# A change to a kernel

A Trainium2 kernel in raw Bass. Each change is traced through the code before it is run; then its result is given, and at the end why.

## The inputs

From the reference program:

~~~python
D_MODEL = 1024
BATCH = 1
SEQ = 256
DEPTH = 1
CHUNK = 64
N_META = 16
Q_BLOCK = 128
HEAD_DIM = 64
ROPE_DIM = HEAD_DIM // 4
ROPE_THETA = 500000.0
SB_HEADS = 8
DSA_HEADS = 8
KV_LATENT = 128
NOPE_DIM = HEAD_DIM - ROPE_DIM
IDX_HEADS = 8
IDX_DIM = 64
TOPK_MAX = 256
N_GROUPS = 4
EXP_PER_GROUP = 8
N_EXPERTS = N_GROUPS * EXP_PER_GROUP
TOP_E = 2
D_EXPERT = 512
EXPERT_BLOCK = 128
NORM_EPS = 1e-6
SB_W = SB_HEADS * HEAD_DIM
DSA_W = DSA_HEADS * HEAD_DIM
SPLITS = (SB_W, SB_W, SB_W, DSA_W, KV_LATENT, ROPE_DIM, IDX_HEADS * IDX_DIM, IDX_DIM, IDX_HEADS, D_MODEL, D_MODEL)
IN_WIDTH = 3 * SB_W + DSA_W + KV_LATENT + ROPE_DIM + IDX_HEADS * IDX_DIM + IDX_DIM + IDX_HEADS + 2 * D_MODEL
DEPTH_2 = 2
PAD = Q_BLOCK - N_META
N_A_LAYERS = DEPTH_2 // 2
N_B_LAYERS = DEPTH_2 - N_A_LAYERS
RMS_EPS = 1e-6
GN_EPS = 1e-5
ROPE_THETA_2 = 10000.0
MASK_VALUE = -1e30
RET_HEADS = 4
RET_QK_DIM = D_MODEL // RET_HEADS
RET_V_DIM = 2 * D_MODEL // RET_HEADS
MLA_HEADS = 8
def setup_inputs(seed=0):
    out = dict(first_inputs(seed))
    for name, value in second_inputs(seed + 1).items():
        if name != "x":
            out[name + "_2"] = value
    return out
def setup_inputs(seed=0):
    import zlib
    import numpy as np
    out = dict(_drawn_inputs(seed))
    spreads = {}
    factors = {'norm_ffn_g': 2.832,
     'b_group': 8.0,
     'b_router': 6.598,
     'norm_mix_g_2': 4.588,
     'norm_ffn_g_2': 4.977,
     'ret_gn_g_2': 8.0,
     'mla_norm_kv_g_2': 8.0,
     'mla_kv_a_norm_g_2': 8.0,
     'mla_q_a_norm_g_2': 8.0,
     'final_g_2': 2.786}
    for name, (base, spread) in spreads.items():
        noise = np.random.default_rng([zlib.crc32(name.encode()), seed]).standard_normal(out[name].shape)
        drawn = base * np.exp(spread * noise) if base else spread * noise
        out[name] = __import__('jax').numpy.asarray(drawn.astype(out[name].dtype))
    for name, factor in factors.items():
        out[name] = (out[name] * factor).astype(out[name].dtype)
    return out
~~~

## The kernel

This version passes the check below. Parts that the changes do not touch are left out, as marked.

~~~python
from contextlib import ExitStack
import numpy as np
import concourse.bass as bass
from concourse import mybir
F32 = mybir.dt.float32
F32R = mybir.dt.float32r
I32 = mybir.dt.int32
ALU = mybir.AluOpType
ACT = mybir.ActivationFunctionType
AX = mybir.AxisListType
P = 128
D = 1024
META = 16
SEQ = 256
T = META + SEQ
CHUNK = 64
KB = D // P
# ... lines 18 to 21 left out
NG, EPG = 4, 8
NE = NG * EPG
# ... lines 24 to 28 left out
ITEMS = NE + OVER
# ... lines 30 to 55 left out
FIRST_SLAB = {}
for _n, (_name, _b) in enumerate(SLABS):
    FIRST_SLAB.setdefault(_name, _n)
N_FIRST = FIRST_SLAB["ret_qk"]
# ... lines 60 to 100 left out
def program(nc, a, out):
# ... lines 102 to 106 left out
    WH = [place(f"wh{i}", [4096], base0 + 49152 + 16384 * i, F32R) for i in range(2)]
    WL = [place(f"wl{i}", [4096], base0 + 81920 + 16384 * i, F32R) for i in range(2)]
    RAWX = place("raw_x", [4096], base0 + 81920 + 16384)
# ... lines 110 to 115 left out
    H, ident, ones, rot, cosw, sinw, gains, rs = fixed.values()
# ... lines 117 to 121 left out
    def wl_of(n):
        return WL[n % 2] if n < N_FIRST else WL[(n + 1) % 2]
    def region(name, shape, off, dt=F32):
        assert R0 + off + 4 * int(np.prod(shape)) <= top, (name, R0 + off + 4 * int(np.prod(shape)) - top)
        return place(name, shape, R0 + off, dt)
    XPT += [region("expert_w6", [4096], 0), place("expert_w7", [4096], base0 + 98304),
            region("expert_w8", [4096], 55680)]
    B = 4 * T
    UH = region("UH", [KB, T], 0, F32R)
    UL = region("UL", [KB, T], 8 * B, F32R)
# ... lines 132 to 175 left out
    PERM = region("PERM", [NT, 2 * WIN], 17280)
# ... lines 177 to 184 left out
    DIAG = region("DIAG", [NT, 4, P], 29056)
# ... lines 186 to 198 left out
    TBL = region("TBL", [ITEMS + 1], ro, I32)
# ... lines 200 to 210 left out
    ST = [region(f"ST{i}", [3, T], 3264 * i) for i in range(2)]
    RO = [region("RO_even", [4, T], 6528), region("RO_odd", [4, T], 17408)]
    RSQ = [region("RSQ_even", [4, T], 10880), region("RSQ_odd", [4, T], 26112)]
    GRS = region("GRS", [T], 15232)
    RHI = region("RHI", [16, T], 59392, F32R)
    RLO = [region(f"RLO{h}", [4, T], 34816 + 6144 * h, F32R) for h in range(RH)]
# ... lines 217 to 227 stand in the diff
    NSQ = region("NSQ", [2, T], 77632)
    NACC = region("NACC", [T], 79808)
    ACC = region("ACC", [T], 80896)
    ACCQ = region("ACCQ", [T], 76544)
    RQS = region("RQS", [T], 82752)
    TH = region("TH", [FB, T], 17408, F32R)
# ... lines 234 to 260 left out
    with ExitStack() as ctx:
        def sem(name):
            return ctx.enter_context(nc.semaphore(name))
        PS = ctx.enter_context(nc.psum_tensor("PS", [P, 8, 512], F32))
        raw_full = [sem(f"raw_full{i}") for i in range(3)]
        lo_first = sem("lo_first")
        hi_done = sem("hi_done")
        lo_done = sem("lo_done")
        unit_done = sem("unit_done")
        freed = {"act": sem("freed_act"), "dve": sem("freed_dve")}
        act_step, dve_step, pool_step = sem("act_step"), sem("dve_step"), sem("pool_step")
        const_in, norm_in, h_in, h_in2, sb_in, bnd_in, dsa_in, moe_in, tab2_in, meta2_in, mla_in = (
            sem(x) for x in ("const_in", "norm_in", "h_in", "h_in2", "sb_in", "bnd_in", "dsa_in", "moe_in", "tab2_in", "meta2_in", "mla_in"))
        dec_in = [sem(f"dec_in{i}") for i in range(3)]
        sq_done, ssq_done, var_done, std_done, nrm_done, nhi_done, nlo_done = (
            sem(x) for x in ("sq_done", "ssq_done", "var_done", "std_done", "nrm_done", "nhi_done", "nlo_done"))
        rot_mm, rot_free, rot_done = sem("rot_mm"), sem("rot_free"), sem("rot_done")
        tt_mm, tt_done = sem("tt_mm"), sem("tt_done")
        gb_sig, sb_neg, sb_z, sb_l, sb_sp, sb_x, sb_e, sb_y, sb_yh, sb_yd = (
            sem(x) for x in ("gb_sig", "sb_neg", "sb_z", "sb_l", "sb_sp", "sb_x", "sb_e", "sb_y", "sb_yh", "sb_yd"))
        ix_mm, ix_relu, ix_used, ix_neg = sem("ix_mm"), sem("ix_relu"), sem("ix_used"), sem("ix_neg")
        kv_mm, kv_done, yb_mm, yb_done = sem("kv_mm"), sem("kv_done"), sem("yb_mm"), sem("yb_done")
        at_l, at_m, at_b, at_e, at_p, at_t, at_ca = (
            sem(x) for x in ("at_l", "at_m", "at_b", "at_e", "at_p", "at_t", "at_ca"))
        z_done, z_hi, z_lo = sem("z_done"), sem("z_hi"), sem("z_lo")
        rt_exp, rt_gd, rt_m = sem("rt_exp"), sem("rt_gd"), sem("rt_m")
        perm_done, tbl_done, ka_zero, diag_done = (
            sem(x) for x in ("perm_done", "tbl_done", "ka_zero", "diag_done"))
        xp_full = [sem(f"xp_full{i}") for i in range(9)]
        xd_done, xw_done, xh_done, xs_done, xt_done, xhid_done, xtr_done, xht_done, xy_done, xye_done, gt_done, xc_done = (
            sem(x) for x in ("xd_done", "xw_done", "xh_done", "xs_done", "xt_done", "xhid_done", "xtr_done",
                             "xht_done", "xy_done", "xye_done", "gt_done", "xc_done"))
        moe_hidden, moe_out, perm_half, dst_done, gt_half, slot_done = (
            sem(x) for x in ("moe_hidden", "moe_out", "perm_half", "dst_done", "gt_half", "slot_done"))
        rank_done, rank_free, rows_done, rows_read, xd_half, xw_half = (
            sem(x) for x in ("rank_done", "rank_free", "rows_done", "rows_read", "xd_half", "xw_half"))
# ... lines 297 to 303 stand in the diff
        rlo_last = sem("rlo_last")
        hi_piece, lo_piece = sem("hi_piece"), sem("lo_piece")
        acc_done, rs_done, col_mm, col_done, msq_done, xm_done, g2_done, h_new, f_gate, gate_t, hg_done, out_done = (
            sem(x) for x in ("acc_done", "rs_done", "col_mm", "col_done", "msq_done", "xm_done", "g2_done",
                             "h_new", "f_gate", "gate_t", "hg_done", "out_done"))
        f_sig, f_hi, f_lo = (sem(x) for x in ("f_sig", "f_hi", "f_lo"))
        stored = sem("stored")
# ... lines 311 to 315 left out
        def sbank(s):
            return PS[:, 4 + s, :]
# ... lines 318 to 324 left out
        def _(sp):
            def load(dst, src, s):
                sp.dma_start(dst, src).then_inc(s, 16)
            def slab(n):
                if n >= 3:
                    sp.wait_ge(lo_done, n - 2)
                if FIRST_SLAB["ret_v"] <= n - 3 < FIRST_SLAB["ret_gate"]:
                    sp.wait_ge(unit_done, UNIT0["rv"] + 3 * (n - 3 - FIRST_SLAB["ret_v"]) + 1)
                name, blocks = SLABS[n]
                load(raw(n)[:, 0:blocks * P], a[name][n - FIRST_SLAB[name]], raw_full[n % 3])
            load(H[:, 0:4, :], a["h_first"][:, 0:4, :], h_in)
            load(ones[:], a["c_ones"], norm_in)
            load(H[:, 4:8, :], a["h_first"][:, 4:8, :], h_in2)
            load(gains[:], a["gains"], norm_in)
            slab(0)
# ... lines 340 to 343 left out
            for n in (1, 2):
                slab(n)
# ... lines 346 to 348 left out
            for n in range(3, 11):
                slab(n)
            sp.wait_ge(rot_done, 10)
            load(BND[:], a["bound"], bnd_in)
            sp.wait_ge(unit_done, SLAB_UNITS[9])
# ... lines 354 to 356 left out
            slab(12)
            sp.wait_ge(sb_yd, PAIRS)
            slab(11)
            sp.wait_ge(yb_mm, 4)
            slab(13)
# ... lines 362 to 364 left out
            sp.wait_ge(unit_done, UNIT0["wo"])
            for name in ("RB", "DESC", "utri", "THR", "IOTA", "WRT", "EBASE", "SLOT"):
                load(small[name][:], a["m_" + name], moe_in)
            sp.wait_ge(lo_done, 12)
            load(XPT[2][:], a["w2"][1], xp_full[2])
            sp.wait_ge(lo_done, 13)
            load(XPT[0][:], a["w13"][1, 0], xp_full[0])
            sp.wait_ge(lo_done, 14)
            load(XPT[1][:], a["w13"][1, 1], xp_full[1])
            sp.wait_ge(unit_done, UNIT0["wo"] + 4)
            load(XPT[3][:], a["w13"][0, 0], xp_full[3])
            load(XPT[5][:], a["w2"][0], xp_full[5])
            sp.wait_ge(unit_done, UNIT0["wo"] + 8)
            load(XPT[4][:], a["w13"][0, 1], xp_full[4])
            sp.wait_ge(nrm_done, 16)
            load(H[:, :, 0:META], a["meta2"], meta2_in)
            load(XPT[6][:], a["w13"][2, 0], xp_full[6])
            load(XPT[7][:], a["w13"][2, 1], xp_full[7])
            sp.wait_ge(ssq_done, 2)
            load(XPT[8][:], a["w2"][2], xp_full[8])
            for e in (3, 4):
                s = e % 2
                sp.wait_ge(xh_done, e - 2)
# ... lines 388 to 393 stand in the diff
                for s in (1, 0):
                    e = sp.value_load(TBL[0:1, bass.ds(i + (2 - s), 1)], min_val=0, max_val=NE - 1)
                    sp.wait_ge(xh_done, i + (1 - s))
                    expert(e, s)
                    sp.wait_ge(xy_done, i + (1 - s))
                    load(XPT[3 * s + 2][:], a["w2"][e], xp_full[3 * s + 2])
            e = sp.value_load(TBL[0:1, bass.ds(items - 1, 1)], min_val=0, max_val=NE - 1)
            sp.wait_ge(xht_done, items)
# ... lines 402 to 415 stand in the diff
            decay(1)
            ahead = FIRST_SLAB["ret_o"] + 2
            for n in range(FIRST_SLAB["ret_gate"] + 1, ahead):
                slab(n)
            sp.wait_ge(gate_t, 16)
            decay(2)
            sp.wait_ge(st_done, 3)
            decay(3)
            for n in range(ahead, FIRST_SLAB["kv_c"]):
                slab(n)
# ... lines 426 to 428 left out
            for n in range(FIRST_SLAB["kv_c"], len(SLABS)):
                slab(n)
            for half in range(2):
                k = slice(4 * half, 4 * half + 4)
                sp.wait_ge(out_done, 4 * (half + 1))
                load(out[:, k, :], OUT[:, k, META:], stored)
            sp.wait_ge(stored, 32)
        @block.tensor
        def _(pe):
# ... lines 438 to 441 left out
            def product(g, n, at_, nk, xh, xl, ready={}, c0=0):
                bank_free(g)
                wh, wl = WH[n % 2], wl_of(n)
                for k in range(nk):
# ... lines 446 to 448 left out
                    for j, (w, x) in enumerate(((wh, xh), (wh, xl), (wl, xh))):
# ... lines 450 to 452 left out
            def slab_ready(n):
                pe.wait_ge(lo_done, n + 1)
            def token_major(g, n, nk, width, col, xh, xl, t0):
                bank_free(g)
                for k in range(nk):
                    c = k * width + col
                    for j, (x, w) in enumerate(((xh, WH[n % 2]), (xl, WH[n % 2]), (xh, wl_of(n)))):
# ... lines 460 to 462 left out
            def token_tail(g, n):
                bank_free(g)
                for k in range(KB):
                    j = k % 4
                    mm = pe.matmul(PS[32 * j:32 * j + 32, g % 4, 0:512], XT[:, k, :], raw(n)[:, 512 * k:512 * k + 512],
# ... lines 468 to 475 left out
            def norm_step(sq, k, nb, c0=0):
                summed[0] += 1
                pe.wait_ge(sq_done, summed[0])
# ... lines 479 to 484 left out
            def products_as_split(g, count, n, nk, xh, xl, parts, c0=0, before=lambda k: None):
                for u in range(count):
                    bank_free(g + u)
                wh, wl = WH[n % 2], wl_of(n)
# ... lines 489 to 500 left out
            def total(count, acc, bank, c0=0):
                pe.wait_ge(acc_done, count)
                pe.matmul(bank[:, c0:T], ones[:], acc[:, c0:], start=True, stop=True).then_inc(ssq_done, 1)
# ... lines 504 to 721 left out
            def routed(k):
# ... lines 723 to 736 left out
                pe.wait_ge(sq_done, summed[0])
# ... lines 738 to 744 left out
            for n in (12, 13):
                if n == 12:
                    slab_ready(n)
                for u in range(4):
                    m = 4 * (n - 12) + u
                    if 4 <= m < 7:
                        pe.wait_ge(lo_piece, 9 + u + 1)
# ... lines 752 to 827 left out
            def hidden(i, s, first=False):
                x, loads = buffers(i, s)
                pe.wait_ge(xht_done, i + (s + 1))
# ... lines 831 to 841 left out
                mm.then_inc(xh_done, 1)
# ... lines 843 to 846 left out
            def outputs(i, s):
                pe.wait_ge(xht_done, i + (s + 3))
                pe.wait_ge(xye_done, i + (s + 2))
# ... lines 850 to 857 left out
            def combine(i, s):
                pe.wait_ge(xye_done, i + (s + 3))
# ... lines 860 to 866 left out
            items = pe.value_load(TBL[0:1, ITEMS:ITEMS + 1], min_val=NE // 2, max_val=ITEMS // 2) * 2
# ... lines 868 to 877 left out
            pe.nop().then_inc(unit_done, 1)
# ... lines 879 to 892 left out
                outputs(i, 0)
                turned(i, 1)
                combine(i, 0)
                outputs(i, 1)
                combine(i, 1)
            expert_pair(2)
# ... lines 899 to 919 stand in the diff
                                           start=(k == 0 and j == 0), stop=(k == KB - 1 and j == 2))
                        if k == KB - 1:
                            mm.then_inc(unit_done, 1)
            def both_norms(k):
                pe.wait_ge(sq_done, 16 + k + 1)
                mm = pe.matmul(sbank(0)[:, META:T], G2[:, k, :], SQ3[:, k, META:], start=(k == 0), stop=(k == KB - 1))
                if k == KB - 1:
                    mm.then_inc(ssq_done, 1)
            pe.wait_ge(g2_done, 2)
# ... lines 929 to 952 stand in the diff
            for h in range(RH):
                slab_ready(n + h)
                if h == 0:
                    pe.wait_ge(xt_done, 1)
                token_tail(UNIT0["rv"] + 3 * h, n + h)
                for j, t0 in enumerate(TOK3[:2]):
                    token_major(UNIT0["rv"] + 3 * h + 1 + j, n + h, KB, 512, 0, *UT, t0)
            n = FIRST_SLAB["ret_gate"]
            def ret_scores(h):
                for j, (c, mk) in enumerate(KEY_COLS):
# ... lines 963 to 966 left out
                    if j == 2:
                        pe.wait_ge(rke_done, h + 1)
# ... lines 969 to 973 left out
            for h in range(4):
                slab_ready(n + h)
                if h == 3:
                    pe.wait_ge(rqk_done, 8)
# ... lines 978 to 981 left out
            def ret_out(k0, k1):
                g, n = UNIT0["rwo"], FIRST_SLAB["ret_o"]
                if k0 == 0:
                    slab_ready(n)
                    for u in range(2):
                        bank_free(g + u)
                for k in range(k0, k1):
# ... lines 989 to 993 left out
                    for u in range(2):
                        c = (16 * u + k) * P
                        for j, (w, x) in enumerate(((WH[n % 2], RHI[:, k, :]), (WH[n % 2], RLO[k // 4][:, k % 4, :]),
                                                    (wl_of(n), RHI[:, k, :]))):
# ... lines 998 to 1199 left out
            pe.wait_ge(acc_done, 49)
            pe.matmul(sbank(0)[:, META:T], ones[:], NACC[:, META:], start=True, stop=False)
            pe.wait_ge(sq_done, 16 + 50)
            pe.matmul(sbank(0)[:, META:T], ones[:], NSQ[:, 1, META:], start=False, stop=True).then_inc(ssq_done, 1)
        @block.scalar
        def _(act):
            steps = [0]
            def link(ins):
                steps[0] += 1
                ins.then_inc(act_step, 1)
                act.wait_ge(act_step, steps[0])
            def hi(n):
                act.wait_ge(raw_full[n % 3], 16 * (n // 3 + 1))
                if n >= 2:
                    act.wait_ge(unit_done, SLAB_UNITS[n - 2])
                w = SLABS[n][1] * P
                act.activation(WH[n % 2][:, 0:w], raw(n)[:, 0:w], ACT.Copy).then_inc(hi_done, 1)
# ... lines 1217 to 1220 left out
            def hi_part(n, q):
                if q == 0:
                    act.wait_ge(raw_full[n % 3], 16 * (n // 3 + 1))
                    act.wait_ge(unit_done, SLAB_UNITS[n - 2])
                w = SLABS[n][1] * P // 4
                c = slice(w * q, w * q + w)
                act.activation(WH[n % 2][:, c], raw(n)[:, c], ACT.Copy)\
                    .then_inc(hi_piece if q < 3 else hi_done, 1)
            def squares(dst, src, nb=1):
                act.activation(dst, src, ACT.Square).then_inc(sq_done, nb)
# ... lines 1231 to 1237 left out
            def scaled(dst, src, gain, k, c0=0):
                c = GAINS[gain] + k
                act.activation(dst, src, ACT.Copy, scale=gains[:, c:c + 1]).then_inc(nhi_done, 1)
            ring = [0]
            def ring_square(src, c0=0):
                j = ring[0]
                ring[0] += 1
                if j >= 2:
                    act.wait_ge(acc_done, 8 + j - 1)
                act.activation(NSQ[:, j % 2, c0:], src, ACT.Square).then_inc(sq_done, 1)
            def high(dst, src, nrm):
                act.wait_ge(nrm_done, nrm)
                act.activation(dst, src, ACT.Copy).then_inc(nhi_done, 1)
# ... lines 1251 to 1286 left out
            act.activation(SBNEG[:], SBM[:], ACT.Copy).then_inc(sb_neg, 1)
            act.activation(IDR[:], ident[:], ACT.Copy).then_inc(sb_neg, 1)
# ... lines 1289 to 1293 left out
            act.activation(WI[:], sbank(2)[:, 0:16].rearrange("p (t h) -> p t h", h=8), ACT.Copy).then_inc(tt_done, 1)
# ... lines 1295 to 1313 left out
            def sb_high(p):
                act.wait_ge(sb_y, p + 1)
                act.activation(YAH[:, p, META:], PS[:, p % 2, META:T], ACT.Copy).then_inc(sb_yh, 1)
            def expanded_keys(p, count):
                act.wait_ge(kv_mm, count)
                act.activation(KH[:, p, :], sbank(p)[:, 0:T], ACT.Copy).then_inc(kv_done, 1)
            def expanded_values(j, count):
                m = DSA_KEYS[j][1]
                act.wait_ge(kv_mm, count)
                act.activation(VH[0:m, j, :], value_bank(j)[0:m, :], ACT.Copy).then_inc(kv_done, 1)
            act.wait_ge(lo_done, 9)
# ... lines 1325 to 1345 left out
            act.wait_ge(lo_done, 11)
# ... lines 1347 to 1365 left out
            for i, (h, t) in enumerate(DSA_STEPS):
# ... lines 1367 to 1376 left out
                act.activation(pt[0:16, (3 + t) * P:(4 + t) * P], b[0:16, 2 * P:3 * P], ACT.Copy).then_inc(at_ca, 1)
# ... lines 1378 to 1381 left out
            for q in range(4):
                hi_part(12, q)
            for m in range(8):
                act.wait_ge(z_done, m + 1)
                act.activation(ZH[:, m, META:], ZT[:, m % 4, META:], ACT.Copy).then_inc(z_hi, 1)
            for q in range(4):
                hi_part(13, q)
            act.activation(small["ROOT"][:], ones[:, 0:1], ACT.Sqrt)
# ... lines 1390 to 1401 left out
            def window():
                act.activation(XW[:], sbank(0)[:, 0:2 * WIN * KB].rearrange("p (k w) -> p k w", k=KB), ACT.Copy)\
                    .then_inc(xw_done, 2)
            act.wait_ge(xd_half, 1)
            act.activation(XW[:, 0:4, :], sbank(0)[:, 0:8 * WIN].rearrange("p (k w) -> p k w", k=4), ACT.Copy)\
                .then_inc(xw_half, 1)
            act.wait_ge(xd_done, 2)
            act.activation(XW[:, 4:8, :], sbank(3)[:, 8 * WIN:16 * WIN].rearrange("p (k w) -> p k w", k=4), ACT.Copy)\
                .then_inc(xw_done, 2)
            act.wait_ge(tbl_done, 1)
            act.nop().then_inc(xye_done, 2)
            act.nop().then_inc(xht_done, 2)
            act.wait_ge(meta2_in, 16)
            act.activation(MSQ[:], H[:, :, 0:META], ACT.Square).then_inc(msq_done, 1)
            def gate(i, s):
                act.wait_ge(xh_done, i + (s + 1))
                act.activation(SG[s][:], PS[:, 5 + s, 0:P], ACT.Sigmoid).then_inc(xs_done, 1)
            def turned(i, s):
                act.wait_ge(xtr_done, i + (s + 1))
                act.activation(HT[s][:], PS[:, 5 + s, 2 * P:3 * P], ACT.Copy).then_inc(xht_done, 1)
            def outputs(i, s):
                act.wait_ge(xy_done, i + (s + 1))
                act.wait_ge(xc_done, i + (s + 1))
                act.activation(YS[s][:], PS[:, 7, 0:2 * P], ACT.Copy).then_inc(xye_done, 1)
            items = act.value_load(TBL[0:1, ITEMS:ITEMS + 1], min_val=NE // 2, max_val=ITEMS // 2) * 2
# ... lines 1427 to 1434 left out
            def expert_pair(i):
                gate(i, 0)
                gate(i, 1)
                act.wait_ge(xd_done, i + 4)
                window()
                turned(i, 0)
                outputs(i, 0)
# ... lines 1442 to 1459 stand in the diff
                hi(n + h + 2)
            act.wait_ge(col_mm, 1)
            act.activation(RCOL[:], sbank(3)[:, 0:4], ACT.Copy).then_inc(col_done, 1)
            act.wait_ge(col_done, 1)
            std(RS1, META)
            for h in range(RH):
# ... lines 1466 to 1468 left out
                hi(n + RH + h + 2)
            for s in range(4):
                for u in range(4):
                    j = 4 * s + u
                    act.wait_ge(freed["dve"], FREED[UNIT0["gate"] + j][1])
                    if j == 0:
                        act.wait_ge(rqk_done, 8)
# ... lines 1476 to 1478 left out
                hi(n + 2 * RH + s + 2)
# ... lines 1480 to 1489 left out
            for h in range(RH):
# ... lines 1491 to 1494 left out
                for v in range(4):
                    act.wait_ge(rn_done, 4 * h + v + 1)
                    act.activation(RHI[:, 4 * h + v, :], RSQ[h % 2][:, v, :], ACT.Copy).then_inc(rhi_done, 1)
            n = FIRST_SLAB["ret_o"]
            for s in range(4):
                for u in range(2):
# ... lines 1501 to 1503 left out
                    scaled(UH[:, m, :], H[:, m, :], "ffn0", m)
                    if s < 3 and u == 0:
                        hi(n + s + 2)
            def ffn(layer, c0=0):
                n = FIRST_SLAB[f"up{layer}"]
                hi(n + 1)
                std(c0=c0)
                f0 = FB * layer
                def high_hidden(p):
                    act.wait_ge(freed["dve"], FREED[UNIT0[f"up{layer}"] + 2 * p + 1][1])
                    act.activation(hidden_tiles(layer, p)[0][:, c0:], FU[p % 2][:, c0:], ACT.Copy).then_inc(f_hi, 1)
# ... lines 1515 to 1552 left out
            act.activation(RCOL[:], sbank(3)[:, 0:4], ACT.Copy).then_inc(col_done, 1)
# ... lines 1554 to 1572 left out
            for i, (h, t) in enumerate(MLA_STEPS):
# ... lines 1574 to 1579 left out
                if t == 0:
                    act.activation(pt[:, 0:P], b[:, 0:P], ACT.Copy)
                    act.activation(pt[0:16, 2 * P:3 * P], b[0:16, P:2 * P], ACT.Copy).then_inc(at_ca, 1)
                else:
                    act.activation(pt[:, 0:4 * P].rearrange("p (j q) -> p j q", j=2)[:, :, P:2 * P],
                                   b[:, 0:2 * P].rearrange("p (j q) -> p j q", j=2), ACT.Copy)
                    act.activation(pt[0:32, 4 * P:5 * P], b[0:32, 2 * P:3 * P], ACT.Copy).then_inc(at_ca, 1)
# ... lines 1587 to 1601 left out
            for s in range(8):
# ... lines 1603 to 1607 left out
                act.activation(HG[:, s, late], H[:, s, late], ACT.Copy, scale=gains[:, c:c + 1]).then_inc(hg_done, 1)
            std(c0=META)
        @block.vector
        def _(dve):
            steps = [0]
            def link(ins):
                steps[0] += 1
                ins.then_inc(dve_step, 1)
                dve.wait_ge(dve_step, steps[0])
            def lo(n):
                dve.wait_ge(hi_done, n + 1)
                w = SLABS[n][1] * P
                dve.tensor_tensor(wl_of(n)[:, 0:w], raw(n)[:, 0:w], WH[n % 2][:, 0:w].bitcast(F32),
                                  ALU.subtract).then_inc(lo_done, 1)
            pieces = [0]
            def lo_part(n, q):
                if q < 3:
                    pieces[0] += 1
                    dve.wait_ge(hi_piece, pieces[0])
                else:
                    dve.wait_ge(hi_done, n + 1)
                w = SLABS[n][1] * P // 4
                c = slice(w * q, w * q + w)
                ins = dve.tensor_tensor(wl_of(n)[:, c], raw(n)[:, c], WH[n % 2][:, c].bitcast(F32), ALU.subtract)
                ins.then_inc(lo_done if q == 3 else lo_piece, 1)
            def freeing(ins, n=1):
                ins.then_inc(freed["dve"], n)
# ... lines 1635 to 1655 left out
            def scale_of_first():
                norms[0] += 1
                dve.wait_ge(ssq_done, norms[0])
                dve.tensor_scalar(rs[:], sbank(0)[:, 0:T], 1.0 / D, EPS, ALU.mult, ALU.add).then_inc(var_done, 1)
# ... lines 1660 to 1664 left out
            dve.wait_ge(hi_done, 1)
            for u in range(4):
                c = slice(1024 * u, 1024 * u + 1024)
                dve.tensor_tensor(WL[0][:, c], RAW[0][:, c], WH[0][:, c].bitcast(F32),
                                  ALU.subtract).then_inc(lo_first if u < 3 else lo_done, 1)
# ... lines 1670 to 1676 left out
            def rotated(j, t, scratch, c0=0):
# ... lines 1678 to 1683 left out
                dve.tensor_tensor(t, t, scratch[j % 2][:, c0:], ALU.add).then_inc(rot_done, 1)
# ... lines 1685 to 1690 left out
            def sb_softplus(p):
                dve.wait_ge(sb_l, p + 1)
                dve.scalar_tensor_tensor(out=SB_L[p % 2][:], in0=PS[:, 4 + 2 * (p % 2):6 + 2 * (p % 2), 0:SBW], scalar=0.0,
                                         in1=SB_L[p % 2][:], op0=ALU.max, op1=ALU.add).then_inc(sb_sp, 1)
            def index_scores(j0, n):
                for j in range(j0, j0 + n):
# ... lines 1697 to 1700 left out
                    if h:
                        dve.wait_ge(ix_used, j)
                        dve.scalar_tensor_tensor(out=sc, in0=RL[j % 4][:, 0:nk], scalar=WI[:, t, h:h + 1], in1=sc,
                                                 op0=ALU.mult, op1=ALU.add).then_inc(ix_used, 1)
# ... lines 1705 to 1715 left out
            def key_mask(t):
# ... lines 1717 to 1720 left out
                dve.tensor_scalar(NEG[:, t, 0:nk], sc, -1.0, BIG, ALU.add, ALU.mult).then_inc(ix_neg, 1)
            def sb_out(p):
                dve.wait_ge(sb_yh, p + 1)
                dve.tensor_tensor(YAL[:, p, META:], PS[:, p % 2, META:T], YAH[:, p, META:].bitcast(F32),
                                  ALU.subtract).then_inc(sb_yd, 1)
# ... lines 1726 to 1766 left out
            def dsa_maxima(i):
# ... lines 1768 to 1773 left out
                dve.tensor_tensor_reduce(PR[i % 4][:, 0:nk], sbank(i % 4)[:, 0:nk], NEG[:, t, 0:nk], 1.0,
                                         -3.4e38, ALU.add, ALU.max, mx).then_inc(at_m, 1)
# ... lines 1776 to 1799 left out
            for m in range(8):
# ... lines 1801 to 1808 left out
                dve.tensor_tensor(ZT[:, m % 4, META:], ZT[:, m % 4, META:], GA[:, m, META:], ALU.add).then_inc(z_done, 1)
# ... lines 1810 to 1822 left out
            LG, RSC = q["LG"], q["RSC"]
            norms[0] += 1
            dve.wait_ge(ssq_done, norms[0])
            dve.tensor_scalar(RSC[:], sbank(1)[:, 72:72 + NT], 1.0 / D, EPS, ALU.mult, ALU.add).then_inc(var_done, 1)
# ... lines 1827 to 1830 left out
            for t in range(NT):
                ins = dve.scalar_tensor_tensor(out=LG[:, t, :], in0=sbank(1)[:, 36 * t:36 * t + 36], scalar=RSC[:, t:t + 1],
# ... lines 1833 to 1847 left out
            for t in range(NT):
                ins = dve.tensor_tensor(q["EM"][:, t, :].rearrange("p (g e) -> p g e", g=NG),
# ... lines 1850 to 1856 left out
            dve.tensor_tensor(q["MM"][:], q["O1"][:], q["O2"][:], ALU.add).then_inc(rt_m, 1)
            dve.tensor_tensor(q["M2"][:], q["M2"][:], q["M1"][:], ALU.subtract).then_inc(rt_exp, 1)
            CC, TA, TF, IO = q["CC"], q["TA"], q["TF"], q["IOTA"]
            DST, GATES, EBASE, CODE = q["DST"], q["GATES"], q["EBASE"], q["CODE"]
# ... lines 1861 to 1876 left out
            dve.tensor_tensor(CODE[:], CODE[:], rank, ALU.add).then_inc(rank_free, 1)
# ... lines 1878 to 1881 left out
            def window(pair):
# ... lines 1883 to 1885 left out
                for t in range(NT):
                    dve.wait_ge(perm_half, pair + (t + 1))
                    ins = dve.scalar_tensor_tensor(out=PERM[:, t, :], in0=IO[:], scalar=DST[:, 1, t:t + 1],
                                                   in1=PERM[:, t, :], op0=ALU.is_equal, op1=ALU.add)
                ins.then_inc(perm_done, 2)
            window(0)
            dve.wait_ge(rt_gd, 3)
            link(dve.tensor_reduce(q["PG"][:], q["GE"][:], AX.X, ALU.add))
            link(dve.scalar_tensor_tensor(out=GATES[:, 0, :], in0=q["M2"][:], scalar=1.0, in1=q["PG"][:],
                                          op0=ALU.add, op1=ALU.mult))
            link(dve.reciprocal(GATES[:, 0, :], GATES[:, 0, :]))
            link(dve.tensor_tensor(GATES[:, 1, :], GATES[:, 0, :], q["M2"][:], ALU.mult))
            for t in range(NT):
                for c, tile in enumerate((DST, GATES)):
                    for o in range(2):
                        ins = dve.tensor_scalar(DIAG[:, t, 2 * c + o, :], ident[:], tile[:, o, t:t + 1], None, ALU.mult)
                ins.then_inc(diag_done, 1)
            dve.wait_ge(diag_done, NT)
            dve.wait_ge(perm_done, 2)
            dve.tensor_scalar(DST[:], DST[:], -2.0 * WIN, None, ALU.add).then_inc(dst_done, 2)
# ... lines 1906 to 1910 left out
            link(dve.tensor_reduce(TF[0:1, ITEMS:ITEMS + 1], TA[0:1, 0:OVER // 2], AX.X, ALU.add))
            link(dve.tensor_scalar(TF[0:1, ITEMS:ITEMS + 1], TF[0:1, ITEMS:ITEMS + 1], float(NE // 2), None, ALU.add))
            dve.tensor_copy(TBL[0:1, :], TF[0:1, :]).then_inc(tbl_done, 1)
            dve.wait_ge(tbl_done, 1)
            dve.nop().then_inc(xc_done, 2)
            dve.nop().then_inc(slot_done, 1)
            def weights(i, s):
# ... lines 1918 to 1924 left out
                dve.tensor_scalar(q["SLOT"][:], q["SLOT"][:], float(WIN), None, ALU.add).then_inc(slot_done, 1)
                dve.tensor_tensor(GT[s][:], GT[s][:], GT2[s][:], ALU.add).then_inc(gt_done, 1)
# ... lines 1927 to 1931 left out
            items = dve.value_load(TBL[0:1, ITEMS:ITEMS + 1], min_val=NE // 2, max_val=ITEMS // 2) * 2
            def next_window(i):
# ... lines 1934 to 1937 left out
                dve.tensor_scalar(DST[:], DST[:], -2.0 * WIN, None, ALU.add).then_inc(dst_done, 2)
# ... lines 1939 to 1946 left out
            weights(0, 0)
            weights(0, 1)
            def expert_pair(i):
                next_window(i)
                weights(i, 0)
                weights(i, 1)
# ... lines 1953 to 1982 stand in the diff
            dve.tensor_scalar(rs[:, META:], sbank(0)[:, META:T], 1.0 / D, EPS * EPS, ALU.mult, ALU.add)\
                .then_inc(var_done, 1)
            root(rs)
# ... lines 1986 to 1992 stand in the diff
                    g = UNIT0["rqk"] + 4 * h + 2 * p
                    b = g % 4
                    dve.wait_ge(unit_done, g + 2)
                    pair = PS[:, b:b + 2, 0:T]
                    dst_ = (RQ, RK)[p]
                    link(dve.tensor_tensor(R1[:], pair, bc(cosw[:].unsqueeze(1), [P, 2, T]), ALU.mult))
                    freeing(dve.tensor_tensor(R2[:], pair, bc(sinw[:].unsqueeze(1), [P, 2, T]), ALU.mult), 2)
                    dve.wait_ge(freed["dve"], FREED[g + 1][1])
                    dve.tensor_tensor(dst_[:, 2 * h, :], R1[:, 0, :], R2[:, 1, :], ALU.subtract)
# ... lines 2002 to 2007 stand in the diff
                c = GAINS["final"] + k
                dve.scalar_tensor_tensor(out=H[:, k, META:], in0=H[:, k, META:], scalar=gains[:, c:c + 1],
                                         in1=RS1[:, META:], op0=ALU.mult, op1=ALU.mult).then_inc(nrm_done, 1)
            for h in range(RH):
                lo(n + RH + h + 2)
                for u, j in enumerate((2, 0, 1)):
                    dve.wait_ge(freed["act"], FREED[UNIT0["rv"] + 3 * h + u][1])
                    dve.tensor_scalar(RVV[h][:, j, :], RVV[h][:, j, :], float(RV), VSUM[:, 3 * h + j:3 * h + j + 1],
                                      ALU.mult, ALU.subtract).then_inc(vc_done, 1)
# ... lines 2017 to 2021 left out
            for s in range(4):
                for u in range(4):
# ... lines 2024 to 2026 left out
                    freeing(dve.tensor_tensor(GATE[:, j, :], gbank(g)[:, 0:T], rs[:], ALU.mult))
                    if j:
                        silu(j - 1)
                if s < 3:
                    lo(n + 2 * RH + s + 2)
# ... lines 2032 to 2047 left out
            lo(n + 2 * RH + 5)
            for h in range(RH):
# ... lines 2050 to 2053 left out
                dve.tensor_tensor(rsq[:, 0:2, :], rsq[:, 0:2, :], rsq[:, 2:4, :], ALU.add).then_inc(rsum_done, 1)
# ... lines 2055 to 2058 left out
                dve.tensor_scalar(GRS[:], sbank(3)[:, 0:T], 1.0 / RV, GN_EPS * RV * RV, ALU.mult, ALU.add).then_inc(gvar, 1)
# ... lines 2060 to 2064 left out
            for v in range(4):
                k = 4 * (RH - 1) + v
                dve.wait_ge(rhi_done, k + 1)
                dve.tensor_tensor(RLO[RH - 1][:, v, :], RSQ[(RH - 1) % 2][:, v, :], RHI[:, k, :].bitcast(F32), ALU.subtract)\
                    .then_inc(rlo_last, 1)
            n = FIRST_SLAB["ret_o"]
            for s in range(4):
                for u in range(2):
                    m = 2 * s + u
                    add_to_h(UNIT0["rwo"] + m, m)
                    if m:
                        dve.wait_ge(nhi_done, 16 + m)
                        remainder(UL[:, m - 1, :], H[:, m - 1, :], UH[:, m - 1, :], "ffn0", m - 1).then_inc(nlo_done, 1)
# ... lines 2078 to 2080 left out
            remainder(UL[:, 7, :], H[:, 7, :], UH[:, 7, :], "ffn0", 7).then_inc(nlo_done, 1)
# ... lines 2082 to 2099 left out
            def scaled_sum(layer, s, c0=0):
# ... lines 2101 to 2104 left out
                dve.tensor_tensor(H[:, s, c0:], FT[s % 2][:, c0:], H[:, s, c0:], ALU.add).then_inc(h_new, 1)
            ffn(0)
            n = FIRST_SLAB["down0"]
            for s in range(8):
                scaled_sum(0, s)
                if s:
                    dve.wait_ge(nhi_done, 24 + s)
                    remainder(UL[:, s - 1, :], H[:, s - 1, :], UH[:, s - 1, :], "kv", s - 1).then_inc(nlo_done, 1)
# ... lines 2113 to 2115 left out
            remainder(UL[:, 7, :], H[:, 7, :], UH[:, 7, :], "kv", 7).then_inc(nlo_done, 1)
# ... lines 2117 to 2163 left out
            def mla_maxima(i):
# ... lines 2165 to 2170 left out
                dve.tensor_tensor_reduce(PR2[i % 2][:, 0:nk], sbank(i % 2)[:, 0:nk], NEG2[:, 144 * t:144 * t + nk], 1.0,
                                         -3.4e38, ALU.add, ALU.max, mx).then_inc(at_m, 1)
# ... lines 2173 to 2176 left out
            for i, (h, t) in enumerate(MLA_STEPS):
# ... lines 2178 to 2186 left out
                if i == 0:
                    lo_part(FIRST_SLAB["kv_b"], 1)
                for name, q in MLA_PIECES.get(i - 1, ()):
                    lo_part(FIRST_SLAB[name], q)
# ... lines 2191 to 2194 left out
            lo_part(n + 1, 3)
            for s in range(2):
# ... lines 2197 to 2203 left out
                if s == 0:
                    lo(n + 2)
# ... lines 2206 to 2209 left out
            for s in range(8):
                scaled_sum(1, s, META)
                if n + s + 2 < len(SLABS):
                    lo(n + s + 2)
# ... lines 2214 to 2218 left out
        def _(pool):
            low_count = [0]
            def lows(dst, hi_, src, nb, c0=0):
                for k in range(nb):
                    low_count[0] += 1
                    pool.wait_ge(nhi_done, low_count[0])
                    pool.tensor_tensor(dst[:, k, c0:], src[:, k, c0:], hi_[:, k, c0:].bitcast(F32), ALU.subtract)\
                        .then_inc(nlo_done, 1)
            pool.memset(KA[:, :, T:], 0.0).then_inc(ka_zero, 1)
            lows(UL, UH, SQ, KB)
            for m in range(8):
                pool.wait_ge(z_hi, m + 1)
                pool.tensor_tensor(ZL[:, m, META:], ZT[:, m % 4, META:], ZH[:, m, META:].bitcast(F32), ALU.subtract)\
                    .then_inc(z_lo, 1)
            for k in range(1, KB - 1):
                pool.wait_ge(sq_done, 8 + k + 1)
                if k > 1:
                    pool.wait_ge(sq_first, k - 1)
                pool.tensor_tensor(UMA[:, META:], (UMA[:] if k > 1 else UMT[:, 0, :])[:, META:], UMT[:, k, META:],
                                   ALU.add).then_inc(sq_first, 1)
            pool.wait_ge(tbl_done, 1)
            for k in range(KB):
                c = GAINS["final"] + k
                ins = pool.tensor_scalar(G2[:, k, :], ones[:], gains[:, c:c + 1], gains[:, c:c + 1], ALU.mult, ALU.mult)
            ins.then_inc(g2_done, 1)
            pool.wait_ge(g2_done, 1)
            pool.tensor_scalar(G2[:], G2[:], EPS, None, ALU.add).then_inc(g2_done, 1)
            pool.wait_ge(meta2_in, 16)
            c, c2 = GAINS["final"], GAINS["mix0"]
# ... lines 2248 to 2253 stand in the diff
                    taken[0] += 1
                    pool.wait_ge(sq_done, 16 + taken[0])
                    if m == 0 and first is None:
                        continue
                    if m > 1 or (m == 1 and first is not None):
                        pool.wait_ge(acc_done, taken[0] - 1)
                    left = (src(0) if m == 1 else dst[:]) if first is None else (first if m == 0 else dst[:])
                    pool.tensor_tensor(dst[:, c0:], left[:, c0:], src(m)[:, c0:], ALU.add)\
# ... lines 2262 to 2268 stand in the diff
            accumulate(NACC1, lambda m: SQ3[:, m, :], 8, None, META)
            for h in range(RH):
                if h < 2:
                    pool.wait_ge(rqk_done, 8)
                else:
                    pool.wait_ge(st_mm, 3 * (h - 1))
                pool.tensor_copy(RKE[h % 2][:].rearrange("p b (j c) -> p b j c", j=4),
                                 RK[:, 2 * h:2 * h + 2, 240:272].unsqueeze(2).broadcast_to([P, 2, 4, 32]))\
                    .then_inc(rke_done, 1)
            for k in range(4 * (RH - 1)):
                h, v = k // 4, k % 4
                pool.wait_ge(rhi_done, k + 1)
                pool.tensor_tensor(RLO[h][:, v, :], RSQ[h % 2][:, v, :], RHI[:, k, :].bitcast(F32), ALU.subtract)\
                    .then_inc(rlo_done, 1)
            def ffn(layer, c0=0):
                for p in range(FB):
                    pool.wait_ge(f_hi, FB * layer + p + 1)
                    th, tl = hidden_tiles(layer, p)
                    pool.tensor_tensor(tl[:, c0:], FU[p % 2][:, c0:], th[:, c0:].bitcast(F32), ALU.subtract)\
# ... lines 2288 to 2292 left out
            pool.wait_ge(acc_done, 24)
            pool.tensor_scalar(ACC[:], NACC[:], EPS * 4 * P / D, None, ALU.mult).then_inc(msq_done, 1)
            pool.tensor_scalar(ACCQ[:], NACC[:], EPS * 6 * P / D, None, ALU.mult).then_inc(msq_done, 1)
            pool.wait_ge(msq_done, 3)
# ... lines 2297 to 2303 left out
def constants():
# ... lines 2305 to 2309 left out
    c["c_ones"] = np.ones((P, P), f4)
    i, j = np.indices((P, P))
    c["c_negu"] = np.where(i >= j, -1.0, 0.0).astype(f4)
    c["c_negones"] = -np.ones((P, P), f4)
    c["m_utri"] = (i < j).astype(f4)
    def swap(period, half):
        r = np.zeros((P, P), f4)
        for m in range(P):
# ... lines 2318 to 2320 left out
            elif w < 2 * half:
# ... lines 2322 to 2441 left out
~~~

## The check

Each version is built for the chip and then run in the instruction-level simulator with its race detector on. The run must end, and the outputs must be finite and agree with the reference within bounds. A version can fail by a data race, a semaphore race, a deadlock, NaN or inf, wrong values, a read of memory that it has not written, or a refusal by the build. The simulator fills memory that was never written with NaN and refuses most reads of bytes that still belong to an earlier tile. The race detector takes semaphore waits and drains, with what follows from them, as order. Queue order serves between TensorE's matmuls and transposes, except in the row-tile case below; on another engine it does not order a compute instruction's write after an earlier compute instruction's read, whatever the distance. It also counts as data races, when nothing orders them, two engines on one PSUM bank and 32-partition quadrant, reads included; two matmuls from different row tiles of one tiling mode into one bank and quadrant; and two Pool instructions in which different Q7 cores both read or both write the same 16 partitions, the cores being counted from each operand's start partition. A wait on an engine's compute instruction covers its earlier compute instructions. Most reads of SBUF or PSUM bytes last written under another tensor's name are refused, padding included.

## Change 1, to the kernel above

~~~diff
--- before.py
+++ after.py
@@ -217,11 +217,12 @@
     G2 = region("G2", [KB, P], 43392)
     RS1 = region("RS1", [T], 47488)
     NACC1 = region("NACC1", [T], 48576)
-    SQ3 = region("SQ3", [KB, T], 64384)
+    SQ3 = region("SQ3", [KB, T], 17408)
+    WHX = region("WHX", [4096], 55680, F32R)
     MSQ = region("MSQ", [KB, META], 74144)
     XM = region("XM", [KB, META], 74656)
     GFG = region("GFG", [KB], 74112)
-    XT = region("XT", [KB, 32], 59392)
+    XT = region("XT", [KB, 32], 72064)
     RCOL = region("RCOL", [4], 83872)
     VSUM = region("VSUM", [12], 83904)
     RKE = [place(f"RKE{i}", [2, P], base0 + 114688 + 4 * (KB * T + 3 * P + T * i)) for i in range(2)]
@@ -297,7 +298,8 @@
         sq_first = sem("sq_first")
         xt_done = sem("tail_done")
         gsig_done = sem("gsig_done")
-        rqk_done, rke_done = sem("rqk_done"), sem("rke_done")
+        rqk_done, rke_done, meta_hi, ms_step = (
+            sem(x) for x in ("rqk_done", "rke_done", "meta_hi", "ms_step"))
         st_mm, st_done, vc_done, gr_done, rsum_done, rsq_done, gv_mm, gvar, gstd, rn_done, rhi_done, rlo_done = (
             sem(x) for x in ("st_mm", "st_done", "vc_done", "gr_done", "rsum_done", "rsq_done", "gv_mm",
                              "gvar", "gstd", "rn_done", "rhi_done", "rlo_done"))
@@ -388,6 +390,8 @@
                 expert(e, s)
                 sp.wait_ge(xy_done, e - 2)
                 load(XPT[3 * s + 2][:], a["w2"][e], xp_full[3 * s + 2])
+            sp.wait_ge(xh_done, 3)
+            slab(N_FIRST)
             sp.wait_ge(tbl_done, 1)
             items = sp.value_load(TBL[0:1, ITEMS:ITEMS + 1], min_val=NE // 2, max_val=ITEMS // 2) * 2
             with sp.Fori(4, items - 2, 2) as i:
@@ -402,14 +406,15 @@
             expert(e, 1)
             sp.wait_ge(xye_done, items)
             load(XPT[5][:], a["w2"][e], xp_full[5])
-            slab(N_FIRST)
             load(rot[:], a["rot_mla"], tab2_in)
             load(cosw[:], a["cos_ret"], tab2_in)
             load(sinw[:], a["sin_ret"], tab2_in)
+            sp.wait_ge(xht_done, items + 1)
+            slab(N_FIRST + 1)
             sp.wait_ge(moe_hidden, 1)
             def decay(h):
                 load(DEC[h % 3][:], a["decay"][h], dec_in[h % 3])
-            for n in range(N_FIRST + 1, FIRST_SLAB["ret_gate"] + 1):
+            for n in range(N_FIRST + 2, FIRST_SLAB["ret_gate"] + 1):
                 slab(n)
             sp.wait_ge(rqk_done, 8)
             decay(0)
@@ -899,21 +904,16 @@
             with pe.Fori(4, items, 2) as i:
                 expert_pair(i)
             pe.nop().then_inc(moe_hidden, 1)
-            pe.wait_ge(msq_done, 1)
-            pe.wait_ge(sq_done, 17)
-            for k in range(KB):
-                pe.matmul(sbank(1)[:, 0:META], ones[:], MSQ[:, k, :], start=(k == 0), stop=(k == KB - 1))
+            pe.wait_ge(xm_done, 3)
+            pe.wait_ge(xye_done, items + 2)
+            pe.matmul(sbank(1)[:, 0:META], ones[:], MSQ[:, 0, :], start=True, stop=True)
+            slab_ready(N_FIRST)
             def first_units(us, ks):
-                wh, wl = WH[N_FIRST % 2], wl_of(N_FIRST)
+                wh, wl = WHX, wl_of(N_FIRST)
                 for k in ks:
                     pe.wait_ge(nhi_done, 8 + k + 1)
                     pe.wait_ge(nlo_done, 8 + k + 1)
                     for u in us:
-                        if k == 0:
-                            if u < 3:
-                                pe.wait_ge(lo_piece, 12 + u + 1)
-                            else:
-                                slab_ready(N_FIRST)
                         c = (u * KB + k) * P
                         for j, (w, x) in enumerate(((wh, UH), (wh, UL), (wl, UH))):
                             mm = pe.matmul(gbank(UNIT0["rqk"] + u)[:, 0:T], w[:, c:c + P], x[:, k, :],
@@ -929,24 +929,21 @@
             n = N_FIRST
             for u in range(4):
                 bank_free(UNIT0["rqk"] + u)
-            both_norms(0)
-            first_units((0, 1), range(0, 1))
-            both_norms(1)
-            first_units((0, 1), range(1, 2))
-            both_norms(2)
-            first_units((0, 1), range(2, 3))
-            both_norms(3)
-            first_units((0, 1), range(3, 4))
-            both_norms(4)
-            first_units((2, 3), range(0, 4))
-            for k in range(5, KB):
+            for k in range(KB):
+                first_units((0, 1), range(k, k + 1))
                 both_norms(k)
-            first_units(range(4), range(4, KB))
-            total(8, NACC1, sbank(2), META)
+            first_units((2, 3), range(KB))
             for h in range(1, RH):
-                slab_ready(n + h)
+                if h > 1:
+                    slab_ready(n + h)
                 for u in range(4):
+                    if h == 1 and u < 3:
+                        pe.wait_ge(lo_piece, 12 + u + 1)
+                    elif h == 1:
+                        slab_ready(n + h)
                     product(UNIT0["rqk"] + 4 * h + u, n + h, 8 * u, KB, *U)
+                    if h == 1 and u == 0:
+                        total(8, NACC1, sbank(2), META)
                 if h == 1:
                     scale_columns(1)
             n = FIRST_SLAB["ret_v"]
@@ -1442,18 +1439,18 @@
                 turned(i, 1)
                 outputs(i, 1)
             expert_pair(2)
+            act.wait_ge(xm_done, 2)
+            act.activation(UH[:, :, 0:META], XM[:], ACT.Copy).then_inc(meta_hi, 1)
+            act.wait_ge(raw_full[N_FIRST % 3], 16 * (N_FIRST // 3 + 1))
+            act.activation(WHX[:], RAWX[:], ACT.Copy).then_inc(hi_done, 1)
             with act.Fori(4, items, 2) as i:
                 expert_pair(i)
-            hi_part(N_FIRST, 0)
-            act.wait_ge(xm_done, 2)
-            act.activation(UH[:, :, 0:META], XM[:], ACT.Copy)
             for m in range(KB):
                 act.wait_ge(moe_out, m + 1)
                 act.activation(UH[:, m, META:], H[:, m, META:], ACT.Copy, scale=GFG[:, m:m + 1]).then_inc(nhi_done, 1)
                 act.activation(SQ3[:, m, META:], H[:, m, META:], ACT.Square).then_inc(sq_done, 1)
-                if m in (0, 2, 3):
-                    hi_part(N_FIRST, 1 + max(0, m - 1))
-            hi(N_FIRST + 1)
+            for q in range(4):
+                hi_part(N_FIRST + 1, q)
             std()
             n = FIRST_SLAB["ret_qk"]
             for h in range(RH):
@@ -1953,30 +1950,34 @@
                 gated(i, 0)
                 gated(i, 1)
             expert_pair(2)
+            dve.wait_ge(meta_hi, 1)
+            dve.tensor_tensor(UL[:, :, 0:META], XM[:], UH[:, :, 0:META].bitcast(F32), ALU.subtract)
+            dve.wait_ge(hi_done, N_FIRST + 1)
+            dve.tensor_tensor(wl_of(N_FIRST)[:], RAWX[:], WHX[:].bitcast(F32), ALU.subtract).then_inc(lo_done, 1)
             with dve.Fori(4, items, 2) as i:
                 expert_pair(i)
             dve.wait_ge(xc_done, items + 2)
             def split_of_sum(m):
                 dve.wait_ge(nhi_done, 8 + m + 1)
-                if m == 0:
-                    dve.tensor_tensor(UL[:, :, 0:META], XM[:], UH[:, :, 0:META].bitcast(F32), ALU.subtract)
                 dve.scalar_tensor_tensor(out=UL[:, m, META:], in0=H[:, m, META:], scalar=GFG[:, m:m + 1],
                                          in1=UH[:, m, META:].bitcast(F32), op0=ALU.mult, op1=ALU.subtract)\
                     .then_inc(nlo_done, 1)
-            for m in range(8):
+            def add_experts(m):
                 dve.tensor_tensor(H[:, m, META:], gbank(m // 2)[:, SEQ * (m % 2):SEQ * (m % 2) + SEQ],
                                   H[:, m, META:], ALU.add).then_inc(moe_out, 1)
+            for m in range(4):
+                add_experts(m)
+            dve.wait_ge(moe_out, 4)
+            freeing(dve.nop(), 3)
+            split_of_sum(0)
+            for m in range(4, 8):
+                add_experts(m)
+                split_of_sum(m - 3)
             dve.wait_ge(moe_out, 8)
-            freeing(dve.nop(), 5)
-            lo_part(N_FIRST, 0)
-            split_of_sum(0)
-            lo_part(N_FIRST, 1)
-            for m in range(1, 4):
+            freeing(dve.nop(), 2)
+            for m in range(5, 8):
                 split_of_sum(m)
-            lo_part(N_FIRST, 2)
-            lo_part(N_FIRST, 3)
-            for m in range(4, 8):
-                split_of_sum(m)
+            lo_part(N_FIRST + 1, 0)
             norms[0] += 1
             dve.wait_ge(ssq_done, norms[0])
             dve.tensor_scalar(rs[:, 0:META], sbank(1)[:, 0:META], 1.0 / D, EPS, ALU.mult, ALU.add)
@@ -1986,7 +1987,6 @@
             dve.wait_ge(tab2_in, 48)
             dve.tensor_tensor(cosw[:], cosw[:], rs[:], ALU.mult)
             link(dve.tensor_tensor(sinw[:], sinw[:], rs[:], ALU.mult))
-            lo(N_FIRST + 1)
             n = FIRST_SLAB["ret_qk"]
             for h in range(RH):
                 for p in range(2):
@@ -2002,6 +2002,9 @@
                     dve.tensor_tensor(dst_[:, 2 * h + 1, :], R2[:, 0, :], R1[:, 1, :], ALU.add)\
                         .then_inc(rqk_done, 1)
                     dve.wait_ge(rqk_done, 2 * h + p + 1)
+                    if h == 0 and p == 0:
+                        for q in range(1, 4):
+                            lo_part(n + 1, q)
                 lo(n + h + 2)
             scale_of(D, RS1, 2, EPS, META)
             for k in range(KB):
@@ -2248,6 +2251,13 @@
             pool.tensor_tensor(GFG[:], gains[:, c:c + KB], gains[:, c2:c2 + KB], ALU.mult).then_inc(xm_done, 1)
             pool.tensor_tensor(XM[:], H[:, :, 0:META], gains[:, c2:c2 + KB].unsqueeze(2).broadcast_to([P, KB, META]),
                                ALU.mult).then_inc(xm_done, 1)
+            pool.wait_ge(msq_done, 1)
+            for k in range(1, KB):
+                ins = pool.tensor_tensor(MSQ[:, 0, :], MSQ[:, 0, :], MSQ[:, k, :], ALU.add)
+                if k < KB - 1:
+                    ins.then_inc(ms_step, 1)
+                    pool.wait_ge(ms_step, k)
+            ins.then_inc(xm_done, 1)
             taken = [0]
             def accumulate(dst, src, nb, first=None, c0=0):
                 for m in range(nb):
@@ -2262,7 +2272,7 @@
                         .then_inc(acc_done, 2 if m == 1 and first is None else 1)
             def ring(m):
                 return NSQ[:, m % 2, :]
-            pool.wait_ge(xm_done, 2)
+            pool.wait_ge(xm_done, 3)
             pool.wait_ge(moe_out, 8)
             pool.tensor_tensor(XT[:], H[:, :, 240:272], GFG[:].unsqueeze(2).broadcast_to([P, KB, 32]), ALU.mult)\
                 .then_inc(xt_done, 1)
~~~

### Trace

1. Diff, in order:
- SQ3 moves to 17408, WHX appears at 55680 (16384 B), XT moves to 72064.
- New semaphores `meta_hi` and `ms_step`.
- SP: `slab(N_FIRST)` is issued after `xh_done` 3, and `slab(N_FIRST + 1)` after `xht_done` items+1.
- PE: pre-summed MSQ, waits on `xm_done` 3 and `xye_done` items+2, reordered first units and norms, and `total(8, NACC1, ...)` moved into h=1 after u=0.
- ACT: UH meta columns and WHX are made before the loop; slab N_FIRST+1 is split in quarters.
- DVE: UL meta columns and the low part of N_FIRST move before the loop; the `moe_out` and split order changes, `freeing` goes 3 then 2, `lo_part(n+1)` is spread.
- Pool: seven MSQ additions, then `xm_done` 3.

2. Does the early slab hit live weights? The waits printed (`lo_done` 12, 13, 14) make XPT[2], [0], [1] the raw buffers, and `expert_w7` shares base0+98304 with RAWX and WL[1]. Item 2 uses w6, w7, w8. `sp.wait_ge(xh_done, 3)` means that item 2's hidden matmuls have finished, so w7 is free. `slab` itself also needs an old `lo_done`, already met.

3. WHX covers 55680..72064, exactly w8. ACT writes it after `expert_pair(2)`, whose `outputs(2, 1)` waited `xy_done` 4, so w2 of item 2 has been read. UH and UL meta columns reach at most 8704+7*1088+64 = 16384, exactly inside w6, whose hidden reads are covered by the `xh_done` wait in `gate`. PERM begins at 17280 and is not touched. DVE then waits `meta_hi` 1 and `hi_done` N_FIRST+1. WL[1] is produced in place from RAWX, elementwise, after ACT's read. Closed.

4. Slab N_FIRST+1: `xht_done` starts at 2, so items+1 means items 0..items-2 were turned; the last slot-0 item has left XPT[0]. With `lo_done` advanced before the loop, slab N_FIRST+3 is guarded mainly by `moe_hidden`. PE reaches that nop only after `combine(i, 1)` waited `xye_done` items+2, behind all output matmuls. Closed.

5. Counts: `hi_piece` and `lo_piece` stand at 12 before and give 13..15 for N_FIRST+1 instead of N_FIRST. PE uses `12 + u + 1` for h=1, matching quarter u of 1024 columns. `lo_part(n+1, 0)` precedes the norm; quarters 1..3 follow the first RQ pair. PE's h=1, u=0 needs quarter 0 and the bank freed by h=0, p=0; u=1 needs quarter 1, which follows. No cycle appears.

6. Pool: `ms_step` increments 1..6 match waits 1..6; k=7 increments `xm_done` to 3. Could `xm_done` 2 be met without XM? The `ms_step` waits cover the earlier XM instruction, so no. PE's sbank(1) write is after `xye_done` items+2 (2 initial plus items), which covers ACT's reads of banks 5..7.

7. Splits: DVE adds m=0..3, split 0, then add 4/split 1 up to add 7/split 4, then 5, 6, 7. Each split waits `nhi_done` 8+m+1, behind ACT's `moe_out` m+1, so H is complete. `freeing` totals 5 as before, and PE waits for all four banks before first use. Closed.

8. SQ3 now covers 17408..26112. What else lives there? The RQ and RK placements are in left-out lines, but the printed overlays constrain them. RLO[h] at 34816+6144h has the stride of RVV[h] ([3, 512] fp32 = 6144 B), filling 34816..59392. RHI fills 59392..76800, the size of a 16-row GATE. RO_odd at 17408 and RSQ_odd at 26112 are 8704 apart, the size of an 8-row RQ or RK, and each covers four rows, those of heads 0 and 1. GATE at 17408 would lose its head-2 rows to RSQ_odd during head 1. So RQ and RK fit 17408..34816 and GATE fits 59392.

9. Then who reads SQ3 when DVE writes its rotated queries? At h=0, p=0 DVE writes `dst_[:, 2 * h, :]` and row 1, bytes 17408..19584, which are SQ3 rows 0 and 1. Readers are PE in `both_norms(k)` and Pool in `accumulate(NACC1, lambda m: SQ3[:, m, :], 8, None, META)`. PE is covered: `ssq_done` is raised at k=7 and DVE waits for it.

10. Is Pool covered? Pool reads rows 0 and 1 at m=1, after `moe_out` 8, the XT product and `sq_done` 18, and signals `acc_done` 2. The printed consumer of that signal on another engine at this point is PE's `total(8, NACC1, ...)`, now after h=1, u=0. DVE at h=0 waits `ssq_done` for both_norms, `root(rs)`, `tab2_in`, `unit_done` g+2 and `freed`. `both_norms` waits only `sq_done` from ACT, and `first_units` waits `nhi_done` and `nlo_done`. None follows `acc_done`.

11. For h=1 the second unit comes after `total`, so RQ rows 2 and up are ordered behind `acc_done` 8. Only head 0 is open. The old SQ3 at 64384 lay in GATE's range, written much later. In time Pool probably reads first, so values may be right, yet no wait makes it so.

12. Ranking: slabs, counts and meta columns close. The one access left open is DVE's first RQ or RK write against Pool's read of SQ3 rows 0 and 1, independent of schedule for an order-based detector, and resting on the inferred placement of RQ/RK. The forecast is a data race.

Verdict before the run: it fails with a data race (chance of passing: 34 in 100).

### Result

The version failed with a data race.

~~~text
RaceCondition: Single-core race (core 0)
WRITE(RQ_185) without proper synchronization with prior op READ(SQ3_214) which is Pool instruction #48, but this WRITE is only synchronized with Pool instructions through #46.
Prior Instruction I-12727 :  PL TensorTensor out=[dt.float32@NACC1_213_set+16:[[272, 128], [1, 256]]] in=[dt.float32@SQ3_214_set+16:[[2176, 128], [1, 256]], dt.float32@SQ3_214_set+288:[[2176, 128], [1, 256]]] op=AluOpType.add  update:S[acc_done]+=2
Current Instruction I-11410 : DVE TensorTensor wait:S[freed_dve]>=31 out=[dt.float32@RQ_185_set:[[2176, 128], [1, 272]]] in=[dt.float32@R1_195_set:[[544, 128], [1, 272]], dt.float32@R2_196_set+272:[[544, 128], [1, 272]]] op=AluOpType.subtract 
~~~

## Trying a fix

Steps 9 and 10 found it: RQ_185's first DVE write against Pool #48's read of SQ3_214, with DVE ordered only through #46. Moving SQ3 set it off. DVE needs `acc_done` 8, Pool's last addition; waiting there keeps the new layout and the late `total`.

~~~diff
--- before.py
+++ after.py
@@ -1986,4 +1986,5 @@
             root(rs)
             dve.wait_ge(tab2_in, 48)
+            dve.wait_ge(acc_done, 8)
             dve.tensor_tensor(cosw[:], cosw[:], rs[:], ALU.mult)
             link(dve.tensor_tensor(sinw[:], sinw[:], rs[:], ALU.mult))
~~~

The sum's first addition raises `acc_done` by 2 and six more by 1, so 8 covers every Pool read of SQ3 before any RQ write. Pool needs only `moe_out` 8, `xm_done` 3 and ACT's squares, all ahead of this wait, so no cycle appears. Later increments follow the counted ones on Pool. The remaining risk is a second fault hidden behind the first, in WHX, XT or the left-out lines. Chance of passing: 82 in 100.

The patched version passed the check.

The run confirms that the wait orders Pool's reads of SQ3 before head 0; the patched version was not run on a chip. It cures the fault and keeps the new layout and the late `total`. The try's "DVE needs `acc_done` 8" asks more than the fault does: the reported read is over at `acc_done` 2. With RQ at 17408 and RK beyond SQ3, which rests on left-out lines, head 0 writes only rows 0 and 1 of SQ3, so 2 would be enough. The wait for 8 also holds head 0 behind Pool's six later additions. The forecast's "Pool needs only" omits Pool's own `pool.wait_ge(acc_done, taken[0] - 1)`, which Pool's additions satisfy.

## Why change 1 failed

The deciding rule is the stated check: only waits and drains order engines. The Trainium skill likewise says that engines run in parallel and synchronize only through semaphores. Before the change the address of SQ3, 64384, protected these lines; the first units preceded `total` there too. The values on a chip could be harmed: if DVE wrote first, NACC1 and the scale RS1 would be wrong.

The trace in hindsight. The forecast of a data race was right. Steps 9 and 10 decided it. Recounted: 16 + 2 = 18 for `sq_done`, 2 + 6 = 8 for `acc_done`, 55680 + 16384 = 72064 for the end of WHX, 17408 + 8704 = 26112 for the end of SQ3. Step 8 rested on left-out placements, inferred from RO_odd, RSQ_odd and RLO; the message confirms that RQ overlaps SQ3 rows read at m=1. Of the two candidates in step 12, RQ is the one reported. The pass of the patched version settles for the simulator the slabs, piece counts and meta columns that steps 2 to 7 closed.

To carry over. When a scratch buffer moves onto bytes that another tensor takes over later, list every reader of the scratch, a Pool sum included, and find for each the wait, direct or through another engine, that orders it before the new writer's first write to the bytes which that reader reads.
